# A change to a kernel

A Trainium2 kernel in raw Bass. Each change is traced through the code before it is run; then its result is given, and at the end why.

## The inputs

From the reference program:

~~~python
D_MODEL = 1024
BATCH = 1
SEQ = 256
DEPTH = 1
D_MIX = D_MODEL
ATTN_HEADS = 8
HEAD_DIM = 64
D_ATTN = ATTN_HEADS * HEAD_DIM
CONV_GROUPS = 8
D_CONV = D_MIX - D_ATTN
CONV_WIDTH = 3
IDX_HEADS = 8
IDX_DIM = 64
MAX_TOPK = 256
Q_BLOCK = 128
PEER_HEADS = 8
PEER_KEYS = 128
PEER_EXPERTS = PEER_KEYS * PEER_KEYS
PEER_HALF = 128
PEER_QDIM = 2 * PEER_HALF
PEER_TOPK = 16
EPS = 1e-6
SPLITS = [D_ATTN, D_ATTN, D_ATTN, D_CONV, D_CONV, D_CONV, IDX_HEADS * IDX_DIM, IDX_DIM, IDX_HEADS]
D_IN = sum(SPLITS)
DEPTH_2 = 2
N_Q_HEADS = 8
N_KV_HEADS = 2
ATTN_WIDTH = N_Q_HEADS * HEAD_DIM
KV_WIDTH = N_KV_HEADS * HEAD_DIM
WINDOW = 128
ATTN_BLOCK = 128
GMLP_GROUPS = 4
GMLP_GROUP_DIM = 128
GMLP_WIDTH = GMLP_GROUPS * GMLP_GROUP_DIM
CHUNK = 128
SPLITS_2 = (ATTN_WIDTH, KV_WIDTH, KV_WIDTH, ATTN_WIDTH,
          GMLP_WIDTH, GMLP_WIDTH, GMLP_WIDTH, D_MODEL, D_MODEL)
IN_WIDTH = sum(SPLITS_2)
ALPHA = (2 * DEPTH_2) ** 0.25
BETA = (8 * DEPTH_2) ** -0.25
LN_EPS = 1e-5
def setup_inputs(seed=0):
    out = dict(first_inputs(seed))
    for name, value in second_inputs(seed + 1).items():
        if name != "x":
            out[name + "_2"] = value
    return out
def setup_inputs(seed=0):
    import zlib
    import numpy as np
    out = dict(_drawn_inputs(seed))
    spreads = {}
    factors = {'norm2_w': 3.552,
     'q_norm_w': 8.0,
     'k_norm_w': 8.0,
     'conv_b': 8.0,
     'attn_out_norm_w': 4.049,
     'conv_out_norm_w': 4.512,
     'b_in_2': 8.0,
     'attn_sinks_2': 58.396,
     'gmlp_ln_g_2': 64.0,
     'gmlp_ln_b_2': 64.0,
     'b_spatial_2': 29.177,
     'b_out_2': 3.041}
    for name, (base, spread) in spreads.items():
        noise = np.random.default_rng([zlib.crc32(name.encode()), seed]).standard_normal(out[name].shape)
        drawn = base * np.exp(spread * noise) if base else spread * noise
        out[name] = __import__('jax').numpy.asarray(drawn.astype(out[name].dtype))
    for name, factor in factors.items():
        out[name] = (out[name] * factor).astype(out[name].dtype)
    return out
~~~

## The kernel

This version passes the check below. Parts that the changes do not touch are left out, as marked.

~~~python
from collections import namedtuple
from contextlib import ExitStack
import concourse.bass as bass
from concourse import mybir
ALU = mybir.AluOpType
ACT = mybir.ActivationFunctionType
AX = mybir.AxisListType.X
F32 = mybir.dt.float32
F32R = mybir.dt.float32r
I32 = mybir.dt.int32
U32 = mybir.dt.uint32
P = 128
T = 256
NT = T // P
D = 1024
KC = D // P
HEADS, DH = 8, 64
HC = HEADS * DH // P
TOPK = 64
IDX_SCALE = (64 ** -0.5) * (8 ** -0.5)
ATT_SCALE = DH ** -0.5
EXPERT_HEADS, KEYS, PICKS = 8, 128, 16
LAYERS = 2
ALPHA = (2 * LAYERS) ** 0.25
RMS_EPS, LN_EPS = 1e-6, 1e-5
LOW = -3.0e38
MASKED = -1.0e30
RING = 4
PRING = 4
WUNIT = KC * 256
WPIECE = KC * P
ADA_RING = 5
ADA_TILES = 6 * D // P
ROWS = 8
U_LEAD = 3
ROUTE_AT = 8
N1W, N2W, B_ADA, CONV_W, CONV_B, ATT_W, CNV_W, Q_W, K_W, COLS = 0, 8, 16, 64, 76, 80, 84, 88, 89, 90
BQ, BK, BUG, BZG, BZA, BGA, BGG, BOUT, LNG, LNB, LCOLS = 0, 4, 5, 9, 13, 17, 25, 33, 41, 49, 57
RV, RVG, RSP, LROWS = 0, 128, 640, 1152
def halves(name, n=512, chunks=KC, width=256):
    return [(name, at, min(width, n - at), chunks) for at in range(0, n, width)]
UNITS_1 = halves("iq") + [("idx", 0, 136, KC)]
# ... lines 43 to 45 left out
MIX_UNITS = len(UNITS_1)
def queries_of(h):
    return ("wq", h * 2 * KEYS, 2 * KEYS, KC)
def keys_of(h):
    return ("sub", h * 2 * KEYS, 4 * KEYS, 1)
PARKED = (2, 3, 4)
# ... lines 52 to 57 left out
def pieces(units):
    out, place = [], 0
    for n, (name, at, width, chunks) in enumerate(units):
        for j in range(width // P):
            out.append(Piece(n, j * P, chunks, place))
            place += 1
        place += name == "idx"
    return out, -(-place // PRING) * PRING
ADA_AFTER = {3: range(16, 21), 6: (21, 22), 7: (23, 24), 8: (25, 26), 9: (27, 28), 18: range(29, 34), 22: range(40, 48)}
ADA_AFTER_PARKED = range(34, 40)
PIECES_1, SPAN_1 = pieces(UNITS_1[:MIX_UNITS])
PIECES_2, SPAN_2 = pieces(UNITS_2)
LO_1 = "p" * 21 + "d" * 16
HI_2 = "paap" + "a" * 10 + "pa" * 4 + "a" * 40
LO_2 = "p" + "d" * 37 + "p" * 20 + "d" * 4
assert len(LO_1) == len(PIECES_1) and len(LO_2) == len(PIECES_2)
def starts(units):
    at = [0]
    for _, _, width, chunks in units:
        at.append(at[-1] + width * chunks)
    return at
AT_1, AT_2 = starts(ALL_UNITS_1), starts(UNITS_2)
SHARED = 6
EARLY_HEADS = 6
ROUTE_STEPS = 24
LAYER_STEPS = 32
assert N2 % RING == 0
def head1(h):
    return 2 * (h % 4) + h // 4
class Chain:
    def __init__(self, eng, sem, spare=None):
        self.eng, self.sem, self.base, self.n, self.spare = eng, sem, 0, 0, spare
    def mark(self, ins):
        self.n += 1
        ins.then_inc(self.sem, 1)
    def wait(self, back=0):
        self.eng.wait_ge(self.sem, self.base + self.n - back)
        if self.spare is not None:
            self.eng.sem_inc(self.spare)
    def link(self, ins):
        self.mark(ins)
        self.wait()
    def enter(self, i, per):
        self.start = self.base + self.n
        self.base, self.n, self.per = i * per + self.start, 0, per
    def leave(self, trips):
        assert self.n == self.per, (self.n, self.per)
        self.base, self.n, self.spare = self.start + trips * self.per, 0, None
def build(nc, a, out):
    ctx = ExitStack()
    with ctx:
        def sb(name, shape, dt=F32):
            return ctx.enter_context(nc.sbuf_tensor(name, shape, dt))
        def sem(name):
            return ctx.enter_context(nc.semaphore(name))
        wring = sb("wring", [P, RING, WUNIT])
        whi = sb("whi", [P, PRING, WPIECE], F32R)
        wlo = sb("wlo", [P, PRING, WPIECE], F32R)
        xh = sb("xh", [P, KC, T], F32R)
        xl = sb("xl", [P, KC, T], F32R)
        rows = sb("rows", [P, 2 * ROWS, D])
        xT = sb("xT", [P, KC, T])
        hT = sb("hT", [P, KC, T])
# ... lines 121 to 124 left out
        cols = sb("cols", [P, COLS])
        lcol = sb("lcol", [P, LAYERS, LCOLS])
        mod = sb("mod", [P, 48])
        gain = sb("gain", [P, KC])
        eps = sb("eps", [P, 2])
        ident = sb("ident", [P, P])
        ones = sb("ones", [P, P])
# ... lines 132 to 134 left out
        rstd = sb("rstd", [P, T])
# ... lines 136 to 145 left out
            def __init__(self, ap, at=0):
                self.ap, self.at = ap, at
            def take(self, n):
                self.at += n
                assert self.at <= self.ap.shape[1]
                return self.ap[:, self.at - n:self.at]
        r1 = Area(flat)
        ada = r1.take(ADA_RING * D).rearrange("p (s d) -> p s d", s=ADA_RING)
        cbc = r1.take(D)
# ... lines 155 to 160 left out
        w1 = Area(work[:, :])
# ... lines 162 to 225 left out
        def full(ap):
            return ap.bitcast(F32)
        pj = ctx.enter_context(nc.psum_tensor("pj", [P, 2, 512], F32))
        aux = ctx.enter_context(nc.psum_tensor("aux", [P, 6, 512], F32))
        h2_tok = [pj[:, :, :].rearrange("p b n -> p (b n)"), aux[:, 0:2, :].rearrange("p b n -> p (b n)")]
        x_loaded, c_loaded, cols_loaded, par_loaded = sem("x_loaded"), sem("c_loaded"), sem("cols_loaded"), sem("par_loaded")
        w_loaded = [sem(f"w_loaded{s}") for s in range(RING)]
        parked_loaded = [sem(f"parked_loaded{k}") for k in range(len(PARKED))]
        ada_loaded = [sem(f"ada_loaded{s}") for s in range(ADA_RING)]
        ada_used = sem("ada_used")
        pool_chain, dve_chain, act_chain = sem("pool_chain"), sem("dve_chain"), sem("act_chain")
        pool_spare, dve_spare, sp_spare = sem("pool_spare"), sem("dve_spare"), sem("sp_spare")
        const_ready = sem("const_ready")
        c_silu = sem("c_silu")
        squares = sem("squares")
        sums = sem("sums")
        std_ready = sem("std_ready")
        h_ready = sem("h_ready")
        h_scaled = sem("h_scaled")
        proj = sem("proj")
        w_hi = {"a": sem("w_hi_act"), "p": sem("w_hi_pool")}
        w_lo = {"d": sem("w_lo_dve"), "p": sem("w_lo_pool")}
        h_split, mix_hi, mix_split = sem("h_split"), sem("mix_hi"), sem("mix_split")
        xh_ready, x_split = sem("xh_ready"), sem("x_split")
        y_hi, y_split, merged_hi, merged_split = sem("y_hi"), sem("y_split"), sem("merged_hi"), sem("merged_split")
        taken_act, taken_dve = sem("taken_act"), sem("taken_dve")
# ... lines 252 to 256 left out
        def at(l, per, k):
            return k if l is None else l * per + k
# ... lines 259 to 285 left out
        def seats(banks):
            out, m = [], 0
            for b, n in enumerate(banks):
                out += [(b, j, m, m + n) for j in range(n)]
                m += n
            return out
        SEATS_1, SEATS_2 = seats(BANKS_1), seats(BANKS_2)
        assert len(SEATS_1) == M1 and len(SEATS_2) == M2
        def chunk_out(m, l=None, width=T):
            b, j, _, _ = (SEATS_1 if l is None else SEATS_2)[m]
            return pj[:, b % 2, j * T:j * T + width]
        def chunk_wait(eng, m, l=None):
            if l is None:
                eng.wait_ge(proj, SEATS_1[m][3])
            else:
                eng.wait_ge(proj, l * M2 + (M1 + SEATS_2[m][3]))
        def done(units, token_major):
            n, out = 0, []
            for name, at, width, _ in units:
                for j in range(width // P):
                    if name not in token_major:
                        n += 1
                        out.append(n)
                    else:
                        n += NT if at and j == 0 else 0
                        out.append(n if at else n + 1)
                n += name == "idx"
            return out
# ... lines 314 to 318 left out
        def bank_free(pe, m, l=None):
            own, at_ = (OWN_1, SEATS_1) if l is None else (OWN_2, SEATS_2)
            b, j, first, _ = at_[m]
            if j == 0 and b >= 2:
                last = at_[first - 1][2]
                who = own[last - 1]
                n = own[:last].count(who)
                taken_ = {"a": taken_act, "d": taken_dve}[who]
                if l is None:
                    pe.wait_ge(taken_, n)
                else:
                    pe.wait_ge(taken_, l * {"a": A2, "d": D2}[who] + {"a": A1, "d": D1}[who] + n)
        def w_wait(eng, n, l=None):
            if l is None:
                eng.wait_ge(w_loaded[n % RING], 16 * (n // RING + 1))
            else:
                eng.wait_ge(w_loaded[(N1 + n) % RING], l * (16 * N2 // RING) + 16 * ((N1 + n) // RING + 1))
        def w_slot(n, l=None):
            _, _, width, chunks = (UNITS_1 if l is None else UNITS_2)[n]
            s = n % RING if l is None else (N1 + n) % RING
            return wring[:, s, 0:chunks * width].rearrange("p (k n) -> p k n", n=width)
        def parts(n, l=None):
            piece = (PIECES_1 if l is None else PIECES_2)[n]
            return [z[:, piece.place % PRING, 0:piece.chunks * P].rearrange("p (k n) -> p k n", n=P) for z in (whi, wlo)]
        def part_pairs(n):
            def at_(k, l):
                s = (PIECES_1 if l is None else PIECES_2)[n].place % PRING
                return [z[:, s:s + 2, k * P:(k + 1) * P] for z in (whi, wlo)]
            return at_
        def piece_of_unit(n, l=None):
            piece = (PIECES_1 if l is None else PIECES_2)[n]
            return w_slot(piece.unit, l)[:, :, piece.column:piece.column + P]
        def split_hi(eng, n, l=None):
            plan, span = (PIECES_1, 0) if l is None else (PIECES_2, SPAN_2)
            if plan[n].column == 0 or (l is not None and HI_2[n - 1] != HI_2[n]):
                w_wait(eng, plan[n].unit, l)
            before = [k for k, z in enumerate(plan) if z.place <= plan[n].place - PRING]
            if before:
                if l is None:
                    eng.wait_ge(proj, DONE_1[before[-1]])
                else:
                    eng.wait_ge(proj, l * M2 + (M1 + DONE_2[before[-1]]))
            elif l is not None:
                last = [k for k, z in enumerate(plan) if z.place <= plan[n].place - PRING + span][-1]
                eng.wait_ge(proj, l * M2 + (M1 + DONE_2[last] - M2))
            if l is None or HI_2[n] == "a":
                nc.scalar.copy(parts(n, l)[0], piece_of_unit(n, l)).then_inc(w_hi["a"], 1)
            else:
                eng.sem_inc(pool_spare)
                eng.tensor_copy(parts(n, l)[0], piece_of_unit(n, l)).then_inc(w_hi["p"], 1)
        def split_lo(eng, who, n, l=None):
            assert (LO_1 if l is None else LO_2)[n] == who
            if l is None:
                eng.wait_ge(w_hi["a"], n + 1)
            else:
                by = HI_2[n]
                eng.wait_ge(w_hi[by], l * HI_2.count(by) + ((len(LO_1) if by == "a" else 0) + HI_2[:n + 1].count(by)))
            hi, lo = parts(n, l)
            eng.tensor_tensor(lo, piece_of_unit(n, l), full(hi), ALU.subtract).then_inc(w_lo[who], 1)
        def split_wait(eng, n, l=None):
            if l is None:
                eng.wait_ge(w_lo[LO_1[n]], LO_1[:n + 1].count(LO_1[n]))
            else:
                who = LO_2[n]
                eng.wait_ge(w_lo[who], l * LO_2.count(who) + (LO_1.count(who) + LO_2[:n + 1].count(who)))
        def last_piece(u, plan):
            return max(n for n, z in enumerate(plan) if z.unit == u)
        def q1(h, t):
            return qn[64 * (h // 4):64 * (h // 4) + 64, h % 4, t * P:(t + 1) * P]
        def k1(h, s):
            return kn[64 * (h // 4):64 * (h // 4) + 64, h % 4, 0:s]
        def q2(h, t):
            return qT[64 * (h // 4):64 * (h // 4) + 64, h % 4, t * P:(t + 1) * P]
        def k2(h, s):
            return kT[64 * (h // 4):64 * (h // 4) + 64, 0:s]
        def probs(buf, t, h):
            s = (t + 1) * P
            return buf[t][:, h * s:(h + 1) * s]
        def probs_T(buf, t, s):
            return buf[t][:, s * HEADS * P:(s + 1) * HEADS * P].rearrange("p (h q) -> p h q", q=P)
        def logit_bank(t, h):
            return aux[:, h // 4, (h % 4) * P:(h % 4 + 1) * P] if t == 0 else \
                aux[:, 2 + h // 2, (h % 2) * T:(h % 2 + 1) * T]
        block = ctx.enter_context(nc.Block())
        @block.sync
        def _(sp):
            sp.dma_start(xT[:, :, :], a["xT"].rearrange("c p t -> p c t")).then_inc(x_loaded, 16)
            def load_ada(n):
                if n >= ADA_RING:
                    sp.wait_ge(ada_used, n - ADA_RING + 1)
                sp.dma_start(ada[:, n % ADA_RING, :], a["w_ada"][n]).then_inc(ada_loaded[n % ADA_RING], 16)
            for n in range(2 * KC):
                load_ada(n)
            for n, (name, at, width, chunks) in enumerate(UNITS_1):
                if n >= RING:
                    was = n - RING
                    if was < MIX_UNITS:
                        split_wait(sp, last_piece(was, PIECES_1))
                        if UNITS_1[was][0] == "idx":
                            sp.wait_ge(proj, DONE_1[last_piece(was, PIECES_1)] + 1)
                    elif UNITS_1[was][0] == "wq":
                        sp.wait_ge(queries, UNITS_1[was][1] // P + 2)
                    else:
                        sp.wait_ge(expert_scores, UNITS_1[was][1] // (2 * KEYS) + 2)
                sp.dma_start(wring[:, n % RING, 0:width * chunks], a["w1"][:, AT_1[n]:AT_1[n + 1]]).then_inc(w_loaded[n % RING], 16)
                for k in ADA_AFTER.get(n, ()):
                    load_ada(k)
                if n == MIX_UNITS - 1:
                    sp.wait_ge(mix_split, NT + HC)
                    for k in range(len(PARKED)):
                        sp.dma_start(parked[k], a["w1"][:, AT_1[N1 + k]:AT_1[N1 + k + 1]]).then_inc(parked_loaded[k], 16)
                    for k in ADA_AFTER_PARKED:
                        load_ada(k)
            sp.wait_ge(queries, 2 * EXPERT_HEADS)
            sp.wait_ge(expert_scores, EXPERT_HEADS)
            with sp.Fori(0, LAYERS) as l:
                for n, (name, at, width, chunks) in enumerate(UNITS_2):
                    slot = (N1 + n) % RING
                    if n == 1:
                        sp.wait_ge(v_loaded[ROWS - 1], 16 * NT * EXPERT_HEADS * PICKS // ROWS)
                        sp.sem_inc(sp_spare)
                    if n >= RING:
                        last = last_piece(n - RING, PIECES_2)
                        if last and PIECES_2[last - 1].unit == n - RING and LO_2[last - 1] != LO_2[last]:
                            split_wait(sp, last - 1, l)
                            sp.sem_inc(sp_spare)
                        split_wait(sp, last, l)
                    else:
                        k = last_piece(n - RING + N2, PIECES_2)
                        who = LO_2[k]
                        sp.wait_ge(w_lo[who], l * LO_2.count(who) + (LO_1.count(who) - LO_2[k + 1:].count(who)))
                    sp.dma_start(wring[:, slot, 0:width * chunks],
                                 a["w2"][bass.ds(l, 1), :, AT_2[n]:AT_2[n + 1]].rearrange("o p n -> (o p) n")).then_inc(w_loaded[slot], 16)
            sp.wait_ge(x_ready, KC * (1 + LAYERS))
            sp.dma_start(out.rearrange("c p t -> p c t"), xT[:, :, :]).then_inc(stored, 16)
            sp.wait_ge(stored, 16)
        @block.gpsimd
        def _(pool):
            chain = Chain(pool, pool_chain)
            spare = pool_spare
            pool.memset(eps[:, 0:1], RMS_EPS).then_inc(const_ready, 1)
            pool.memset(eps[:, 1:2], LN_EPS).then_inc(const_ready, 1)
            pool.memset(ones[:, :], 1.0).then_inc(const_ready, 1)
            pool.memset(zeros[:, 0:1], 0.0).then_inc(u_used, ROWS)
            pool.memset(zeros[:, 1:], 0.0).then_inc(v_used, ROWS)
            pool.memset(mean[:, :], 1.0 / D).then_inc(const_ready, 1)
            chain.link(pool.memset(ident[:, :], 0.0))
            pool.affine_select(out=ident[:, :], in_=ident[:, :], compare_op=ALU.not_equal, fill=1.0, base=0,
                               pattern=[[-1, P]], channel_multiplier=1).then_inc(const_ready, 1)
            chain.link(pool.memset(blk[:, :], 1.0))
            pool.affine_select(out=blk[:, 0:DH], in_=blk[:, 0:DH], compare_op=ALU.is_ge, fill=0.0, base=DH - 1,
                               pattern=[[0, DH]], channel_multiplier=-1).then_inc(const_ready, 1)
            pool.affine_select(out=blk[:, DH:], in_=blk[:, DH:], compare_op=ALU.is_ge, fill=0.0, base=-DH,
                               pattern=[[0, DH]], channel_multiplier=1).then_inc(const_ready, 1)
            pool.iota(count16[:, :], pattern=[[1, PICKS]], base=0, channel_multiplier=0).then_inc(const_ready, 1)
            pool.memset(u[:, :, 0:2], 0.0).then_inc(const_ready, 1)
            for n in range(10):
                split_lo(pool, "p", n)
            for t in range(NT):
                pool.wait_ge(idx_score, t + 1)
                pool.affine_select(out=score[t], in_=score[t], compare_op=ALU.is_ge, fill=LOW, base=t * P,
                                   pattern=[[-1, (t + 1) * P]], channel_multiplier=1).then_inc(idx_causal, 1)
                split_lo(pool, "p", 10 + t)
            for n in range(12, LO_1.count("p")):
                split_lo(pool, "p", n)
            pool.wait_ge(par_loaded, 48)
            pool.affine_select(out=wsT[:, :, :], in_=wsT[:, :, :], compare_op=ALU.is_ge, fill=0.0, base=0,
                               pattern=[[0, LAYERS * 4], [1, P]], channel_multiplier=-1).then_inc(const_ready, 1)
            base = 4 + 2 + 4 + 4 + NT
            for c in range(HC):
                pool.wait_ge(taken_act, base + 4 + c + 1)
                pool.tensor_tensor(u[:, c, 2:], u[:, c, 2:], cc[:, c, :], ALU.mult).then_inc(u_ready, 1)
            def gather(which, par, i, j):
                table, at, loaded, used = (a["peer_u"], 0, u_loaded, u_used) if which == "u" else (a["peer_v"], ROWS, v_loaded, v_used)
                if which == "v" and j < 2 * len(PARKED):
                    pool.wait_ge(queries, 2 * PARKED[j // 2] + 2)
                pool.wait_ge(used, i * (2 * PICKS) + (par * PICKS + j + 1))
                pool.sem_inc(spare)
                pool.indirect_dma_start(
                    out=rows[:, at + j % ROWS, :], out_offset=None, in_=table,
                    in_offset=bass.IndirectOffsetOnAxis(ap=expert[par % 2][:, j:j + 1], axis=0)) \
                    .then_inc(loaded[j % ROWS], 16)
            def picked_rows(par, i, more=True):
                for j in range(ROWS):
                    gather("v", par, i, j)
                if more:
                    pool.wait_ge(routed, 2 * i + (par + 2))
                    pool.sem_inc(spare)
                for k in range(PICKS):
                    if more:
                        gather("u", par + 1, i, k)
                    if 0 <= k - U_LEAD + 1 < PICKS - ROWS:
                        gather("v", par, i, ROWS + k - U_LEAD + 1)
# ... lines 512 to 542 left out
        def _(act):
            chain = Chain(act, act_chain)
            act.dma_start(cbc, a["c"].partition_broadcast(P).rearrange("p o d -> p (o d)")).then_inc(c_loaded, 16)
            act.dma_start(cols[:, :], a["cols"]).then_inc(cols_loaded, 16)
            act.wait_ge(c_loaded, 16)
            nc.scalar.activation(cbc, cbc, ACT.Silu).then_inc(c_silu, 1)
            act.wait_ge(x_loaded, 16)
            for c in range(KC):
                nc.scalar.activation(sq[:, c, :], xT[:, c, :], ACT.Square).then_inc(squares, 1)
            act.wait_ge(const_ready, 2)
            act.wait_ge(sums, 1)
            nc.scalar.activation(rstd[:, :], aux[:, 0, 0:T], ACT.Sqrt, bias=eps[:, 0:1], scale=1.0 / D).then_inc(std_ready, 1)
            rounded = [0]
            def round_to(n, l=None):
                for k in range(rounded[0], n):
                    if l is None or HI_2[k] == "a":
                        split_hi(act, k, l)
                rounded[0] = n
            round_to(2)
            for c in range(KC):
                act.wait_ge(h_scaled, c + 1)
                nc.scalar.activation(xh[:, c, :], hT[:, c, :], ACT.Identity, bias=mod[:, c:c + 1])
                nc.scalar.activation(hT[:, c, :], hT[:, c, :], ACT.Identity, bias=mod[:, c:c + 1]).then_inc(h_ready, 1)
            round_to(PRING)
            act.dma_start(wsT[:, :, :], a["wsT"].rearrange("g s t -> s g t")).then_inc(par_loaded, 16)
            act.dma_start(sink[:, :, :].rearrange("p l h -> p (l h)"),
                          a["sink"].partition_broadcast(P).rearrange("p o d -> p (o d)")).then_inc(par_loaded, 16)
            act.dma_start(lcol[:, :, :], a["lcol"]).then_inc(par_loaded, 16)
            taken = [0]
            def take(dst, func=ACT.Copy, l=None, width=T, sq_to=None, **kw):
                m = taken[0]
                taken[0] += 1
                chunk_wait(act, m, l)
                if sq_to is not None:
                    nc.scalar.activation(sq_to, chunk_out(m, l, width), ACT.Square).then_inc(qk_sq, 1)
                nc.scalar.activation(dst, chunk_out(m, l, width), func, **kw).then_inc(taken_act, 1)
            for c in range(4):
                take(iqT[:, c, :])
# ... lines 581 to 597 left out
            def qk_root(n):
                for b in range(2):
                    act.wait_ge(qk_sum, 2 * n + b + 1)
                    nc.scalar.activation(sq[:, 4 * n + 2 * b:4 * n + 2 * b + 2, :].rearrange("p c t -> p (c t)"),
                                         aux[:, 2 * n + b, :], ACT.Sqrt, bias=eps[:, 0:1], scale=1.0 / DH).then_inc(qk_std, 1)
            qk_root(0)
            for t in range(NT):
# ... lines 605 to 611 left out
            def exps(s, buf, t, l=None):
                act.wait_ge(s["negmax"], at(l, NT, t + 1))
                for h in range(HEADS):
                    nc.scalar.activation(probs(buf, t, h), probs(buf, t, h), ACT.Exp, bias=smax[:, t, h:h + 1],
                                         accum_out=ssum[:, t, h:h + 1]).then_inc(s["probs"], 1)
            def p_out(s, buf, t, l=None):
                for k in range(t + 1):
                    for hh in range(2):
                        b = 2 * t + 2 * k + hh
                        act.wait_ge(s["p_turned"], at(l, 6, b + 1))
                        nc.scalar.copy(probs_T(buf, t, k)[:, 4 * hh:4 * hh + 4, :].rearrange("p h q -> p (h q)"), aux[:, b, :]) \
                            .then_inc(s["p_out"], 1)
# ... lines 624 to 642 left out
            act.wait_ge(conv_sum, 1)
            nc.scalar.activation(rstd[:, :], aux[:, 4, 0:T], ACT.Sqrt, bias=eps[:, 0:1], scale=1.0 / 512).then_inc(conv_std, 1)
            for t in range(NT):
                ts = slice(t * P, (t + 1) * P)
                act.wait_ge(att1["y_turned"], t + 1)
                for c in range(HC):
                    nc.scalar.activation(yaT[:, c, ts], aux[:, 2 + t, c * P:(c + 1) * P], ACT.Copy,
                                         scale=cols[:, ATT_W + c:ATT_W + c + 1]).then_inc(att1["y_done"], 1)
                act.wait_ge(att1["y_done"], (t + 1) * HC)
                nc.scalar.copy(xh[:, 0:HC, ts], yaT[:, :, ts]).then_inc(mix_hi, 1)
            for c in range(HC):
                act.wait_ge(conv_done, c + 1)
                nc.scalar.copy(xh[:, HC + c, :], cc[:, c, :]).then_inc(mix_hi, 1)
            for c in range(KC):
                act.wait_ge(taken_dve, c + 1)
                nc.scalar.activation(sq[:, c, :], xT[:, c, :], ACT.Square).then_inc(squares, 1)
                if c in (1, 3):
                    round_to(c + 34)
            act.wait_ge(sums, 2)
            nc.scalar.activation(rstd[:, :], aux[:, 5, 0:T], ACT.Sqrt, bias=eps[:, 0:1], scale=1.0 / D).then_inc(std_ready, 1)
            for c in range(KC):
                act.wait_ge(h_scaled, KC + c + 1)
                nc.scalar.activation(hT[:, c, :], hT[:, c, :], ACT.Identity, bias=mod[:, 3 * KC + c:3 * KC + c + 1]).then_inc(h_ready, 1)
            def next_head(g):
                nc.scalar.copy(s_cur[:, :, :].rearrange("p s k -> p (s k)"),
                               s_all[:, bass.ds(g, 1), :].rearrange("p o k -> p (o k)")).then_inc(s_taken, 1)
            def scored(lo, hi):
                for h in range(lo, hi):
                    for s in range(2):
                        act.wait_ge(queries, 2 * h + s + 1)
                        if h >= 2:
                            act.wait_ge(expert_scores, h - 1)
                        nc.scalar.copy(pq[:, h % 2, s, :], aux[:, 4 + s, 0:T]).then_inc(queries_out, 1)
                    act.wait_ge(expert_scores, h + 1)
                    nc.scalar.copy(s_all[:, h::EXPERT_HEADS, :], aux[:, h % 2, :].rearrange("p (n k) -> p n k", n=NT)).then_inc(scores_out, 1)
            def gate_exps(t, par, i, first=False, last=False):
                g = t * EXPERT_HEADS + par
                if first:
                    act.wait_ge(routed, 1)
                else:
                    act.wait_ge(diag_ready, 2 * i + g)
                nc.scalar.activation(gate, top, ACT.Exp, bias=negtop, accum_out=gate_sum).then_inc(gate_exp, 1)
                if not last:
                    next_head(2 * i + (g + 1))
            def gelus(t, par, i):
                g = t * EXPERT_HEADS + par
                act.wait_ge(u_used, i * (2 * PICKS) + ((g + 1) * PICKS + ROWS))
                nc.scalar.activation(act_dots, dots, ACT.Gelu_apprx_tanh).then_inc(dots_act, 1)
# ... lines 691 to 722 left out
            def input_hi(l):
                for c in range(KC):
                    act.wait_ge(x_ready, l * KC + (c + 1))
                    nc.scalar.copy(xh[:, c, :], xT[:, c, :]).then_inc(xh_ready, 1)
            input_hi(0)
            with act.Fori(0, LAYERS) as l:
                taken[0] = 0
                def col(n):
                    return lcol[:, bass.ds(l, 1), n:n + 1].rearrange("p o n -> p (o n)")
# ... lines 732 to 763 left out
                for t in range(NT):
                    act.wait_ge(vn_stat, l * NT + (t + 1))
                    nc.scalar.activation(mv[:, t, 1:2], mv[:, t, 1:2], ACT.Sqrt, bias=eps[:, 1:2]).then_inc(vn_std, 1)
                for c in range(KC):
                    take(sga[:, c, :], ACT.Sigmoid, l, bias=col(BGA + c))
# ... lines 769 to 776 left out
                for c in range(HC):
                    nc.scalar.copy(xh[:, c, :], ya2T[:, c, :]).then_inc(y_hi, 1)
                for c in range(KC - 2, KC):
                    take(sgg[:, c, :], ACT.Sigmoid, l, bias=col(BGG + c))
# ... lines 781 to 808 left out
        def _(pe):
# ... lines 810 to 812 left out
            def next_pieces(n, l=None):
                first = piece[0]
                piece[0] += n
                for k in range(first, first + n):
                    split_wait(pe, k, l)
                return first
            def by_parts(o, w, x, start=True, stop=True):
                mm(o, w[0], x[0], start=start, stop=False)
                mm(o, w[0], x[1], start=False, stop=False)
                return mm(o, w[1], x[0], start=False, stop=stop)
            def input_parts(ready, count, at=0):
                seen = set()
                def chunk_parts(k):
                    if k not in seen:
                        pe.wait_ge(ready, count(k))
                        seen.add(k)
                    return xh[:, at + k, :], xl[:, at + k, :]
                return chunk_parts
            def whole(x, n, l=None):
                for _ in range(n):
                    hi, lo = parts(next_pieces(1, l), l)
                    chunks = hi.shape[1]
                    m = chunk[0]
                    chunk[0] += 1
                    bank_free(pe, m, l)
                    for k in range(chunks):
                        ins = by_parts(chunk_out(m, l), (hi[:, k, :], lo[:, k, :]), x(k), k == 0, k == chunks - 1)
                    ins.then_inc(proj, 1)
# ... lines 841 to 883 left out
            def qk_sums(n):
                pe.wait_ge(qk_sq, 4 * n + 4)
                pe.wait_ge(idx_relu, 2 + 2 * n)
                for b in range(2):
                    mm(aux[:, 2 * n + b, :], blk[:, :], sq[:, 4 * n + 2 * b:4 * n + 2 * b + 2, :].rearrange("p c t -> p (c t)"),
                       start=True, stop=True).then_inc(qk_sum, 1)
# ... lines 890 to 893 left out
            def logits(s, q, k, l=None):
                for t in range(NT):
                    for h in range(HEADS):
                        ins = mm(logit_bank(t, h), q(h, t), k(h, (t + 1) * P), start=True, stop=True)
                        if h % (4 >> t) == (4 >> t) - 1:
                            ins.then_inc(s["logits"], 1)
            def turn_p(s, buf, l=None):
                for t in range(NT):
                    pe.wait_ge(s["probs"], at(l, NT * HEADS, (t + 1) * HEADS))
                    for k in range(t + 1):
                        for h in range(HEADS):
                            b = 2 * t + 2 * k + h // 4
                            ins = nc.tensor.transpose(aux[:, b, (h % 4) * P:(h % 4 + 1) * P], probs(buf, t, h)[:, k * P:(k + 1) * P], ident[:, :])
                            if h % 4 == 3:
                                ins.then_inc(s["p_turned"], 1)
            def sum_v(s, buf, v, l=None):
                for t in range(NT):
                    pe.wait_ge(s["p_out"], at(l, 6, 2 if t == 0 else 6))
                    for h in range(HEADS):
                        for k in range(t + 1):
                            ins = mm(aux[:, t, h * DH:(h + 1) * DH], probs_T(buf, t, k)[:, h, :], v(h, k), start=(k == 0), stop=(k == t))
                    ins.then_inc(s["summed"], 1)
            def turn_y(s, y, l=None):
                for t in range(NT):
                    pe.wait_ge(s["y_ready"], at(l, NT, t + 1))
                    for c in range(HC):
                        ins = nc.tensor.transpose(aux[:, 2 + t, c * P:(c + 1) * P], y[:, t, c * P:(c + 1) * P], ident[:, :])
                    ins.then_inc(s["y_turned"], 1)
# ... lines 922 to 938 left out
            ins.then_inc(sums, 1)
            pe.wait_ge(h_ready, 2 * KC)
            def turn_h2(t):
                for c in range(KC):
                    ins = nc.tensor.transpose(h2_tok[t][:, c * P:(c + 1) * P], hT[:, c, t * P:(t + 1) * P], ident[:, :])
                ins.then_inc(h2_turned, 1)
# ... lines 945 to 972 left out
            def zero_sums(t):
                for b in range(2):
                    mm(aux[:, 2 + 2 * t + b, :], zeros[:, :], hT[:, 0:2, :].rearrange("p c t -> p (c t)"),
                       start=True, stop=False, skip_group_check=True)
            def sum_rows(t, par, i, picks=PICKS):
                g = t * EXPERT_HEADS + par
                pe.wait_ge(diag_ready, 2 * i + (g + 1))
                for j in range(picks):
                    pe.wait_ge(v_loaded[j % ROWS], i * 64 + 16 * (2 * g + j // ROWS + 1))
                    for b in range(2):
                        ins = mm(aux[:, 2 + 2 * t + b, :], diag[:, j, :], rows[:, ROWS + j % ROWS, b * 512:(b + 1) * 512],
                                 start=False, stop=False, skip_group_check=True)
                    ins.then_inc(v_used, 1)
            def turn_sums(t):
                for b in range(2):
                    pe.wait_ge(peer_out, 2 * t + b + 1)
                    for c in range(4):
                        ins = nc.tensor.transpose(h2_tok[t][:, (4 * b + c) * P:(4 * b + c + 1) * P],
                                                  peer_tok[:, (4 * b + c) * P:(4 * b + c + 1) * P], ident[:, :])
                    ins.then_inc(peer_turned, 1)
# ... lines 993 to 1013 left out
            with pe.Fori(0, LAYERS) as l:
                chunk[0], piece[0] = 0, 0
                pe.wait_ge(const_ready, 10)
                def bias_row(n, width):
                    return brow[:, bass.ds(l, 1), n:n + width].rearrange("o l n -> o (l n)")
                x = input_parts(x_split, lambda k: l * KC + (k + 1))
# ... lines 1020 to 1064 left out
        @block.vector
        def _(dve):
            v = nc.vector
            spare = dve_spare
            chain = Chain(dve, dve_chain)
            def ada_dots(lo, hi):
                for n in range(lo, hi):
                    dve.wait_ge(ada_loaded[n % ADA_RING], 16 * (n // ADA_RING + 1))
                    tile = ada[:, n % ADA_RING, :]
                    v.tensor_tensor_reduce(tile, tile, cbc, 1.0, 0.0, ALU.mult, ALU.add, mod[:, n:n + 1]).then_inc(ada_used, 1)
            def ada_bias(lo, hi):
                dve.wait_ge(ada_used, hi)
                chain.link(v.tensor_tensor(mod[:, lo:hi], mod[:, lo:hi], cols[:, B_ADA + lo:B_ADA + hi], ALU.add))
            def ada_tiles(lo, hi):
                ada_dots(lo, hi)
                ada_bias(lo, hi)
            def part(n):
                return mod[:, n * KC:(n + 1) * KC]
            def norm(n, weight, scale):
                chain.link(v.tensor_scalar(gain[:, :], part(scale), 1.0, None, ALU.add))
                chain.link(v.tensor_tensor(gain[:, :], gain[:, :], cols[:, weight:weight + KC], ALU.mult))
                dve.wait_ge(std_ready, n + 1)
                chain.link(v.reciprocal(rstd[:, :], rstd[:, :]))
                for c in range(KC):
                    v.scalar_tensor_tensor(hT[:, c, :], xT[:, c, :], gain[:, c:c + 1], rstd[:, :], ALU.mult, ALU.mult).then_inc(h_scaled, 1)
            dve.wait_ge(c_silu, 1)
            dve.wait_ge(cols_loaded, 16)
            ada_tiles(0, 2 * KC)
            dve.wait_ge(x_loaded, 16)
            norm(0, N1W, 1)
            for c in range(KC):
                dve.wait_ge(h_ready, c + 1)
                v.tensor_tensor(xl[:, c, :], hT[:, c, :], full(xh[:, c, :]), ALU.subtract).then_inc(h_split, 1)
            ada_tiles(2 * KC, 3 * KC)
            dve.wait_ge(taken_act, 6)
            for h in range(HEADS):
                for t in range(NT):
                    dve.wait_ge(idx_relu, 2 * t + h // (4 >> t) + 1)
                    w, r = iw[:, t, head1(h):head1(h) + 1], probs(relu, t, h)
                    if h == 0:
                        chain.mark(v.tensor_scalar(score[t], r, w, None, ALU.mult))
                    else:
                        chain.wait(back=1)
# ... lines 1108 to 1126 left out
            for n, (z, w) in enumerate(((qn, Q_W), (kn, K_W))):
# ... lines 1128 to 1130 left out
                chain.link(v.reciprocal(r, r))
                v.scalar_tensor_tensor(z, z, cols[:, w:w + 1], r, ALU.mult, ALU.mult).then_inc(qk_ready, 1)
            def mask_logits(s, buf, bias, t, l=None):
                for h in range(HEADS):
                    dve.wait_ge(s["logits"], at(l, 6, 2 * t + h // (4 >> t) + 1))
                    if l is not None:
                        dve.sem_inc(spare)
                    chain.mark(v.tensor_tensor_reduce(probs(buf, t, h), logit_bank(t, h), bias(t, h), ATT_SCALE, LOW,
                                                      ALU.add, ALU.max, smax[:, t, h:h + 1]))
                chain.wait()
            lowered = [LO_1.count("p")]
            def low_to(n, l=None):
                for k in range(lowered[0], n):
                    split_lo(dve, "d", k, l)
                lowered[0] = n
            low_to(25)
            ada_dots(3 * KC, 3 * KC + ADA_RING)
            dve.wait_ge(keep_ready, 2)
            for t in range(NT):
                mask_logits(att1, p_buf, lambda t, h: keep[t], t)
                v.tensor_scalar(smax[:, t, :], smax[:, t, :], -1.0, None, ALU.mult).then_inc(att1["negmax"], 1)
                low_to(27 + 2 * t)
            def over_sums(s, y, t, l=None):
                chain.link(v.reciprocal(ssum[:, t, :], ssum[:, t, :]))
                dve.wait_ge(s["summed"], at(l, NT, t + 1))
                return v.tensor_tensor(y[:, t, :].rearrange("p (h d) -> p h d", d=DH),
                                       aux[:, t, :].rearrange("p (h d) -> p h d", d=DH),
                                       ssum[:, t, :].unsqueeze(2).broadcast_to([P, HEADS, DH]), ALU.mult)
# ... lines 1159 to 1189 left out
            for t in range(NT):
                ts = slice(t * P, (t + 1) * P)
                dve.wait_ge(mix_hi, t + 1)
                v.tensor_tensor(xl[:, 0:HC, ts], yaT[:, :, ts], full(xh[:, 0:HC, ts]), ALU.subtract).then_inc(mix_split, 1)
            for c in range(HC):
                dve.wait_ge(mix_hi, NT + c + 1)
                v.tensor_tensor(xl[:, HC + c, :], cc[:, c, :], full(xh[:, HC + c, :]), ALU.subtract).then_inc(mix_split, 1)
            late = 4 * KC
            ada_dots(3 * KC + ADA_RING, late)
# ... lines 1199 to 1210 left out
            def flat2(ap):
                return ap.rearrange("p s k -> p (s k)")
# ... lines 1213 to 1226 left out
            def route(i, g):
# ... lines 1228 to 1242 left out
                if g:
                    dve.wait_ge(v_used, i * (2 * PICKS) + ((g - 1) * PICKS + ROWS))
                v.scalar_tensor_tensor(expert[g % 2], picked[:, 0, :], float(KEYS), picked[:, 1, :], ALU.mult, ALU.add).then_inc(routed, 1)
            def picked_head(t, par, i, more=True):
                g = t * EXPERT_HEADS + par
                for j in range(PICKS):
# ... lines 1249 to 1251 left out
                    row = rows[:, j % ROWS, :]
                    v.tensor_tensor_reduce(row, row, h2_tok[t], 1.0, 0.0, ALU.mult, ALU.add, dots[:, j:j + 1]).then_inc(u_used, 1)
                dve.wait_ge(gate_exp, 2 * i + (g + 1))
                chain.link(v.reciprocal(gate_inv, gate_sum))
# ... lines 1256 to 1272 left out
            def join(t, b):
                dve.wait_ge(peer_turned, 2 * t + b + 1)
                for c in range(4 * b, 4 * b + 4):
                    x = xT[:, c, t * P:(t + 1) * P]
                    ins = v.scalar_tensor_tensor(x, h2_tok[t][:, c * P:(c + 1) * P], mod[:, 5 * KC + c:5 * KC + c + 1], x, ALU.mult, ALU.add)
                    if t:
                        ins.then_inc(x_ready, 1)
# ... lines 1280 to 1292 left out
            for b in range(2):
                half = slice(b * 512, (b + 1) * 512)
                v.tensor_tensor(peer_tok[:, half], aux[:, 4 + b, :], row[:, half], ALU.add).then_inc(peer_out, 1)
            for b in range(2):
                join(1, b)
            with dve.Fori(0, LAYERS) as l:
                chain.enter(l, LAYER_STEPS)
                chain.spare = spare
                def taken(n):
                    dve.wait_ge(taken_act, l * A2 + (A1 + n))
                def col(n):
                    return lcol[:, bass.ds(l, 1), n:n + 1].rearrange("p o n -> p (o n)")
                lowered[0] = 1
                def merged_low(c):
                    dve.wait_ge(merged_hi, l * KC + (c + 1))
                    v.tensor_tensor(xl[:, c, :], sga[:, c, :], full(xh[:, c, :]), ALU.subtract).then_inc(merged_split, 1)
                low_to(1, l)
                for c in range(KC):
                    dve.wait_ge(xh_ready, l * KC + (c + 1))
                    v.tensor_tensor(xl[:, c, :], xT[:, c, :], full(xh[:, c, :]), ALU.subtract).then_inc(x_split, 1)
                low_to(12, l)
                for t in range(NT):
# ... lines 1315 to 1319 left out
                for t in range(NT):
# ... lines 1321 to 1324 left out
                    dve.wait_ge(att2["negmax"], l * NT + (t + 1))
                    v.tensor_tensor(ssink[:, t, :], smax[:, t, :], sk, ALU.add).then_inc(att2["sink_in"], 1)
                    low_to(16 + 2 * t, l)
                low_to(26, l)
# ... lines 1329 to 1355 left out
                for c in range(2 * HC):
                    dve.wait_ge(y_hi, l * 2 * HC + (c + 1))
                    v.tensor_tensor(xl[:, c, :], (ya2T if c < HC else ug)[:, c % HC, :], full(xh[:, c, :]), ALU.subtract).then_inc(y_split, 1)
                taken(A2)
                for c in range(2 * KC):
# ... lines 1361 to 1387 left out
def kernel(**inputs):
# ... lines 1389 to 1392 left out
    def units(plan, w):
        out = []
        for name, at, width, chunks in plan:
            z = w[name][:, at:at + width]
            out.append(z.reshape(chunks, P, width).transpose(1, 0, 2).reshape(P, chunks * width))
        return np.concatenate(out, 1)
    def col(z):
        return z.reshape(-1, P).T
# ... lines 1401 to 1407 left out
    def cut(z, n, width):
        return z[..., at2[n]:at2[n] + width]
# ... lines 1410 to 1435 left out
    for name, z in arrays.items():
        arrays[name] = z = np.ascontiguousarray(z)
        aps[name] = nc.dram_tensor("in_" + name, z.shape, mybir.dt.from_np(z.dtype), kind="ExternalInput").ap()
    out = nc.dram_tensor("out_T", (KC, P, T), F32, kind="ExternalOutput").ap()
# ... lines 1440 to 1443 left out
~~~

## The check

Each version is built for the chip and then run in the instruction-level simulator with its race detector on. The run must end, and the outputs must be finite and agree with the reference within bounds. A version can fail by a data race, a semaphore race, a deadlock, NaN or inf, wrong values, a read of memory that it has not written, or a refusal by the build. The simulator fills memory that was never written with NaN and refuses most reads of bytes that still belong to an earlier tile.

## Change 1, to the kernel above

~~~diff
--- before.py
+++ after.py
@@ -30,6 +30,7 @@
 WUNIT = KC * 256
 WPIECE = KC * P
 ADA_RING = 5
+UNIT_0_AFTER = 12
 ADA_TILES = 6 * D // P
 ROWS = 8
 U_LEAD = 3
@@ -67,10 +68,12 @@
 ADA_AFTER_PARKED = range(34, 40)
 PIECES_1, SPAN_1 = pieces(UNITS_1[:MIX_UNITS])
 PIECES_2, SPAN_2 = pieces(UNITS_2)
-LO_1 = "p" * 21 + "d" * 16
+LO_1 = "d" * 4 + "p" * 17 + "d" * 16
 HI_2 = "paap" + "a" * 10 + "pa" * 4 + "a" * 40
 LO_2 = "p" + "d" * 37 + "p" * 20 + "d" * 4
 assert len(LO_1) == len(PIECES_1) and len(LO_2) == len(PIECES_2)
+def ada_column(n):
+    return n if n >= 2 * KC else n // 2 + (KC if n % 2 == 0 else 0)
 def starts(units):
     at = [0]
     for _, _, width, chunks in units:
@@ -239,6 +242,7 @@
         c_silu = sem("c_silu")
         squares = sem("squares")
         sums = sem("sums")
+        h_weighted, rstd_ready, mod_ready = sem("h_weighted"), sem("rstd_ready"), sem("mod_ready")
         std_ready = sem("std_ready")
         h_ready = sem("h_ready")
         h_scaled = sem("h_scaled")
@@ -406,9 +410,13 @@
             def load_ada(n):
                 if n >= ADA_RING:
                     sp.wait_ge(ada_used, n - ADA_RING + 1)
-                sp.dma_start(ada[:, n % ADA_RING, :], a["w_ada"][n]).then_inc(ada_loaded[n % ADA_RING], 16)
+                sp.dma_start(ada[:, n % ADA_RING, :], a["w_ada"][ada_column(n)]).then_inc(ada_loaded[n % ADA_RING], 16)
+            def load_unit(n):
+                sp.dma_start(wring[:, n % RING, 0:AT_1[n + 1] - AT_1[n]], a["w1"][:, AT_1[n]:AT_1[n + 1]]).then_inc(w_loaded[n % RING], 16)
             for n in range(2 * KC):
                 load_ada(n)
+                if n == UNIT_0_AFTER - 1:
+                    load_unit(0)
             for n, (name, at, width, chunks) in enumerate(UNITS_1):
                 if n >= RING:
                     was = n - RING
@@ -420,7 +428,8 @@
                         sp.wait_ge(queries, UNITS_1[was][1] // P + 2)
                     else:
                         sp.wait_ge(expert_scores, UNITS_1[was][1] // (2 * KEYS) + 2)
-                sp.dma_start(wring[:, n % RING, 0:width * chunks], a["w1"][:, AT_1[n]:AT_1[n + 1]]).then_inc(w_loaded[n % RING], 16)
+                if n:
+                    load_unit(n)
                 for k in ADA_AFTER.get(n, ()):
                     load_ada(k)
                 if n == MIX_UNITS - 1:
@@ -472,14 +481,18 @@
                                pattern=[[0, DH]], channel_multiplier=1).then_inc(const_ready, 1)
             pool.iota(count16[:, :], pattern=[[1, PICKS]], base=0, channel_multiplier=0).then_inc(const_ready, 1)
             pool.memset(u[:, :, 0:2], 0.0).then_inc(const_ready, 1)
-            for n in range(10):
+            pool.wait_ge(rstd_ready, 1)
+            for c in range(KC):
+                pool.wait_ge(h_weighted, c + 1)
+                pool.tensor_tensor(hT[:, c, :], hT[:, c, :], rstd[:, :], ALU.mult).then_inc(h_scaled, 1)
+            for n in range(4, 10):
                 split_lo(pool, "p", n)
             for t in range(NT):
                 pool.wait_ge(idx_score, t + 1)
                 pool.affine_select(out=score[t], in_=score[t], compare_op=ALU.is_ge, fill=LOW, base=t * P,
                                    pattern=[[-1, (t + 1) * P]], channel_multiplier=1).then_inc(idx_causal, 1)
                 split_lo(pool, "p", 10 + t)
-            for n in range(12, LO_1.count("p")):
+            for n in range(12, LO_1.rindex("p") + 1):
                 split_lo(pool, "p", n)
             pool.wait_ge(par_loaded, 48)
             pool.affine_select(out=wsT[:, :, :], in_=wsT[:, :, :], compare_op=ALU.is_ge, fill=0.0, base=0,
@@ -549,6 +562,9 @@
             act.wait_ge(x_loaded, 16)
             for c in range(KC):
                 nc.scalar.activation(sq[:, c, :], xT[:, c, :], ACT.Square).then_inc(squares, 1)
+            act.wait_ge(cols_loaded, 16)
+            for c in range(KC):
+                nc.scalar.activation(hT[:, c, :], xT[:, c, :], ACT.Copy, scale=cols[:, N1W + c:N1W + c + 1]).then_inc(h_weighted, 1)
             act.wait_ge(const_ready, 2)
             act.wait_ge(sums, 1)
             nc.scalar.activation(rstd[:, :], aux[:, 0, 0:T], ACT.Sqrt, bias=eps[:, 0:1], scale=1.0 / D).then_inc(std_ready, 1)
@@ -558,11 +574,14 @@
                     if l is None or HI_2[k] == "a":
                         split_hi(act, k, l)
                 rounded[0] = n
-            round_to(2)
             for c in range(KC):
+                if 2 * c == UNIT_0_AFTER:
+                    round_to(2)
                 act.wait_ge(h_scaled, c + 1)
-                nc.scalar.activation(xh[:, c, :], hT[:, c, :], ACT.Identity, bias=mod[:, c:c + 1])
-                nc.scalar.activation(hT[:, c, :], hT[:, c, :], ACT.Identity, bias=mod[:, c:c + 1]).then_inc(h_ready, 1)
+                act.wait_ge(mod_ready, 2 * c + 2)
+                for h in (xh, hT):
+                    ins = nc.scalar.activation(h[:, c, :], hT[:, c, :], ACT.Identity, bias=mod[:, c:c + 1], scale=gain[:, c:c + 1])
+                ins.then_inc(h_ready, 1)
             round_to(PRING)
             act.dma_start(wsT[:, :, :], a["wsT"].rearrange("g s t -> s g t")).then_inc(par_loaded, 16)
             act.dma_start(sink[:, :, :].rearrange("p l h -> p (l h)"),
@@ -1071,7 +1090,8 @@
                 for n in range(lo, hi):
                     dve.wait_ge(ada_loaded[n % ADA_RING], 16 * (n // ADA_RING + 1))
                     tile = ada[:, n % ADA_RING, :]
-                    v.tensor_tensor_reduce(tile, tile, cbc, 1.0, 0.0, ALU.mult, ALU.add, mod[:, n:n + 1]).then_inc(ada_used, 1)
+                    v.tensor_tensor_reduce(tile, tile, cbc, 1.0, 0.0, ALU.mult, ALU.add,
+                                           mod[:, ada_column(n):ada_column(n) + 1]).then_inc(ada_used, 1)
             def ada_bias(lo, hi):
                 dve.wait_ge(ada_used, hi)
                 chain.link(v.tensor_tensor(mod[:, lo:hi], mod[:, lo:hi], cols[:, B_ADA + lo:B_ADA + hi], ALU.add))
@@ -1089,12 +1109,29 @@
                     v.scalar_tensor_tensor(hT[:, c, :], xT[:, c, :], gain[:, c:c + 1], rstd[:, :], ALU.mult, ALU.mult).then_inc(h_scaled, 1)
             dve.wait_ge(c_silu, 1)
             dve.wait_ge(cols_loaded, 16)
-            ada_tiles(0, 2 * KC)
-            dve.wait_ge(x_loaded, 16)
-            norm(0, N1W, 1)
-            for c in range(KC):
+            lowered = [0]
+            def low_to(n, l=None):
+                for k in range(lowered[0], n):
+                    split_lo(dve, "d", k, l)
+                lowered[0] = n
+            def h_low(c):
                 dve.wait_ge(h_ready, c + 1)
                 v.tensor_tensor(xl[:, c, :], hT[:, c, :], full(xh[:, c, :]), ALU.subtract).then_inc(h_split, 1)
+            for c in range(KC):
+                ada_dots(2 * c, 2 * c + 2)
+                if c == 2:
+                    dve.wait_ge(std_ready, 1)
+                    v.reciprocal(rstd[:, :], rstd[:, :]).then_inc(rstd_ready, 1)
+                dve.wait_ge(ada_used, 2 * c + 2)
+                v.tensor_scalar(gain[:, c:c + 1], mod[:, KC + c:KC + c + 1], cols[:, B_ADA + KC + c:B_ADA + KC + c + 1], ones[:, 0:1],
+                                ALU.add, ALU.add).then_inc(mod_ready, 1)
+                v.tensor_tensor(mod[:, c:c + 1], mod[:, c:c + 1], cols[:, B_ADA + c:B_ADA + c + 1], ALU.add).then_inc(mod_ready, 1)
+                if c:
+                    h_low(c - 1)
+                if 2 * c == UNIT_0_AFTER:
+                    low_to(1)
+            h_low(KC - 1)
+            low_to(4)
             ada_tiles(2 * KC, 3 * KC)
             dve.wait_ge(taken_act, 6)
             for h in range(HEADS):
@@ -1138,11 +1175,7 @@
                     chain.mark(v.tensor_tensor_reduce(probs(buf, t, h), logit_bank(t, h), bias(t, h), ATT_SCALE, LOW,
                                                       ALU.add, ALU.max, smax[:, t, h:h + 1]))
                 chain.wait()
-            lowered = [LO_1.count("p")]
-            def low_to(n, l=None):
-                for k in range(lowered[0], n):
-                    split_lo(dve, "d", k, l)
-                lowered[0] = n
+            lowered[0] = LO_1.rindex("p") + 1
             low_to(25)
             ada_dots(3 * KC, 3 * KC + ADA_RING)
             dve.wait_ge(keep_ready, 2)
~~~

### Trace

1. The diff, hunk by hunk:
 - `UNIT_0_AFTER = 12` is added.
 - `LO_1` becomes 4 d, 17 p, 16 d. `ada_column` permutes the first 16 ada tiles.
 - Semaphores `h_weighted`, `rstd_ready`, `mod_ready` are added.
 - SP: `load_ada` uses the permuted column; `load_unit(0)` is issued after ada tile 11.
 - Pool: multiplies `hT` by `rstd`, increments `h_scaled`; its `split_lo` starts at 4 and ends at `rindex("p") + 1`.
 - ACT: writes `hT` from `xT` times `cols`; `round_to(2)` moves to c = 6; the Identity takes scale `gain` and waits on `mod_ready`.
 - DVE: the dots write the permuted `mod` column. The loop over c mixes dots, reciprocal, `gain`, `mod` and `h_low`; `lowered` and `low_to` move earlier.

2. Columns. For n = 0, 1, `ada_column` gives 8, 0; for n = 6, 7 it gives 11, 3; for n = 14, 15 it gives 15, 7. DVE iteration c therefore fills `mod` columns KC + c and c, the two columns its next two instructions read. Those follow `dve.wait_ge(ada_used, 2 * c + 2)`, and DVE itself makes those increments. SP and DVE use the same map. `gain` becomes (scale + bias) + 1, as in the first instruction of the removed `norm(0, ...)`; its second factor, the weight in `cols`, now comes in ACT's write of `hT`, so the product agrees. The values hold.

3. Ada ring. `load_ada(n)` still waits for `ada_used >= n - 4`. Tile 11 waits for 7, which comes in iteration c = 3. Unit 0 goes to wring slot 0, and `if n:` keeps it from being loaded twice. `w_loaded[0]` still gets 16 for unit 0. Nothing is lost here.

4. Split ownership. Pieces 0 to 3 are d, 4 to 20 are p, 21 to 36 are d. Pool handles 4 to 9, 10, 11 and 12 to 20: 17 pieces. DVE handles 0 by `low_to(1)`, 1 to 3 by `low_to(4)`, then from `lowered[0] = 21`. The prefix counts in `split_wait` follow `LO_1`, and the loop's counts use `LO_1.count(who)`. Every piece has exactly one writer, in counted order.

5. New `hT` path. ACT writes `hT[:, c]` after `x_loaded` and `cols_loaded`, then increments `h_weighted`. Pool waits for `h_weighted >= c + 1` and `rstd_ready >= 1`. Pool touches only SBUF here, so the rule that it cannot access PSUM is respected. ACT waits for `h_scaled >= c + 1` and `mod_ready >= 2 * c + 2`, writes `xh`, then `hT`. Both outputs are made from the Pool's product, since `xh` is written first. `h_scaled` reaches 8 from Pool and grows later from `norm` on DVE. The data edges are present.

6. Is `ones[:, 0:1]` written before DVE reads it at c = 0? Pool writes it by `pool.memset(ones[:, :], 1.0)` with an increment of `const_ready`. DVE's waits before that read are `c_silu`, `cols_loaded`, `ada_loaded` and `ada_used`. `c_silu` comes from ACT after only `c_loaded`; the ada loads come from SP, which waits only for `ada_used`. None leads back to Pool. The wait through `std_ready`, behind ACT's `const_ready` wait, comes only at c = 2. So the read at c = 0 has no ordering edge to the memset. In time the memset, one of Pool's first instructions, has a lead of a Silu and DMA loads whose fixed cost the Trainium skill's DMA page puts near 2 µs each. The values would likely be there, but the ordering gap is real.

7. Does the DVE loop progress? Its queue is strict FIFO by the TensorE page of the Trainium skill, so a wait holds everything behind it.
 - c = 0: dots 0 and 1; `ada_used` 2; `gain` column 0; `mod` column 0; `mod_ready` 2. `if c:` is false.
 - c = 1: dots 2 and 3; `if c == 2` is false; `ada_used` 4; `mod_ready` 4. Then `h_low(0)` runs, whose first line is `dve.wait_ge(h_ready, c + 1)` with argument 0, so it needs `h_ready >= 1`.
 - c = 2 would hold `v.reciprocal(rstd[:, :], rstd[:, :]).then_inc(rstd_ready, 1)`, but it lies behind that wait.

8. Can `h_ready` reach 1 without c = 2? Its first increment is ACT's `ins.then_inc(h_ready, 1)` at c = 0, behind `act.wait_ge(h_scaled, c + 1)`. The first increment of `h_scaled` is now Pool's multiply, since the first use of `norm` is gone. That multiply is behind `pool.wait_ge(rstd_ready, 1)`. The printed increment of `rstd_ready` is the reciprocal in DVE's iteration c = 2. The later ACT increments of `h_ready` lie behind the same queue. The semaphore is new in this diff, and the diff holds only this one increment, so omitted old lines cannot add another. The cycle is DVE on `h_ready`, ACT on `h_scaled`, Pool on `rstd_ready`, and back to DVE.

9. Could SP or PE break the cycle? SP with `ada_used` 4 issues tiles up to 8 and then waits for 5. PE supplies `sums`, which lets ACT reach `std_ready` 1, but DVE is not yet at the line that waits for it. Neither feeds `h_ready`, so DVE stays at c = 1.

10. Remaining places. At c = 6 ACT would run `round_to(2)` before its `h_scaled` wait; unit 0 needs only seven dots, and DVE's `low_to(1)` follows `h_low(5)`, whose ACT work comes earlier. That interleaving would be free of a cycle. `gain` is rewritten by `norm` only after all eight `h_low` waits, so ACT's reads of it are finished.

11. Weighing. Two faults stand: the unordered read of `ones` at c = 0, and the wait cycle at c = 1. The first depends on the detector objecting to a read that comes well after the memset in time. The second stops the run on every schedule after four dots, with three engines waiting on each other. The forecast is a hang, with a reported data race on `ones` as the alternative.

Verdict before the run: it deadlocks (chance of passing: 2 in 100).

### Result

The version failed with a data race.

~~~text
RaceCondition: Single-core race (core 0)
READ(ones) without proper synchronization with prior op WRITE(ones) which is Pool instruction #7, but this READ is only synchronized with Pool instructions through #4.
Prior Instruction I-483 :  PL Memset out=[dt.float32@ones_set:[[128, 128], [1, 128]]] mode=Const constant=1065353216  update:S[const_ready]++1
Current Instruction I-6531 : DVE TensorScalarPtr wait:S[ada_used]>=2 out=[dt.float32@gain_set:[[8, 128], [1, 1]]] in=[dt.float32@mod_set+8:[[48, 128], [1, 1]], dt.float32@cols_set+24:[[90, 128], [1, 1]], dt.float32@ones_set:[[128, 128], [1, 1]]] op0=AluOpType.add reverse0=False op1=AluOpType.add reverse1=False apply_transpose=False is_tensor_scalar_addr=False is_scalar_tensor_tensor=False is_tensor_tensor_scan=False negate_second_output=False  update:S[mod_ready]++1
~~~

## Trying a fix

Step 6 found this race: the message's WRITE(ones) is Pool #7, I-483, while DVE's I-6531 at `ada_used` >= 2 is ordered only through Pool #4. `const_ready` >= 3 counts both `eps` memsets and `ones`. Steps 7 and 8 found the `rstd_ready` cycle behind it; reciprocal must precede `h_low(0)`, hence c = 1.

~~~diff
--- before.py
+++ after.py
@@ -1110,4 +1110,5 @@
             dve.wait_ge(c_silu, 1)
             dve.wait_ge(cols_loaded, 16)
+            dve.wait_ge(const_ready, 3)
             lowered = [0]
             def low_to(n, l=None):
@@ -1120,5 +1121,5 @@
             for c in range(KC):
                 ada_dots(2 * c, 2 * c + 2)
-                if c == 2:
+                if c == 1:
                     dve.wait_ge(std_ready, 1)
                     v.reciprocal(rstd[:, :], rstd[:, :]).then_inc(rstd_ready, 1)
~~~

The third `const_ready` increment is the `ones` memset, and every printed increment of that semaphore comes from Pool in order, so the read is ordered. With the reciprocal in iteration 1, Pool can raise `h_scaled` and ACT `h_ready` before `h_low(0)` waits. `std_ready` needs `sums` from PE, whose early lines are left out but likely need only the squares and constants. A further unordered access in the new `hT` path is the remaining risk; a pass is likely. Chance of passing: 84 in 100.

The patched version passed the check.

The run confirms that the two edits together pass; it tested neither alone, and the patched version was not run on a chip. They cure both the race and the wait cycle. Dots 4 and 5 of c = 2 now stand behind DVE's `std_ready` wait. That `sums` needs only squares and constants was a guess at left-out PE lines.

## Why change 1 failed

The rule comes from the message: a read needs an ordering edge from the write, however early the write runs. The Trainium skill's overview page agrees that unsynchronized access by two engines to one memory is a real hazard. Before the change, `norm` added an immediate 1.0, so this read did not exist. On a chip the memset would probably finish first, but nothing guarantees it.

The second rule is that a wait must not stand in its queue ahead of the instruction on which its own count depends. Before the change DVE made the reciprocal and the `h_scaled` increments itself, in `norm`, ahead of its `h_ready` waits. The failing version's wait cycle at c = 1 should hang a chip on every run (not run).

The trace in hindsight. Step 11 chose wrongly. It called the `ones` fault one that "depends on the detector objecting to a read that comes well after the memset in time", and so ranked the hang first. That assumed the detector weighs time; it checks ordering edges, and step 6 had already found the edge missing. The printed order also decided it: the `tensor_scalar` on `ones` executes at c = 0, while DVE blocks for good only in `h_low(0)` at c = 1. The race is met before the queue can stop.

Step 6's claim that none of the waits "leads back to Pool" is broader than the message, which credits DVE with some earlier Pool instructions; the printed lines do not show by which path. The missing edge to the memset stands.

Steps 7 and 8 hold by the code, though no run reached the cycle: the race stopped the failing version first, and the patched version no longer has it.

To carry over. When an operand newly reads a constant written by another engine, find the wait that covers its write before the first read, even if the write is surely early. When a missing edge and a wait cycle both stand in one engine's queue, compare which instruction executes first.
